# A change to a kernel

A Trainium2 kernel in Tile. Each change is traced through the code before it is run; then its result is given, and at the end why.

## The inputs

From the reference program:

~~~python
D_MODEL = 2048
BATCH = 1
SEQ = 512
DEPTH = 1
GRID_W = 64
CTX_LEN = 256
EPS = 1e-6
ATT_HEADS = 16
ATT_KV_HEADS = 4
HEAD_DIM = 64
D_ATT = ATT_HEADS * HEAD_DIM
D_KV = ATT_KV_HEADS * HEAD_DIM
WINDOW = 128
BLOCK = 128
ROPE_THETA = 10000.0
SSD_HEADS = 16
SSD_HEAD_DIM = 64
D_SSD = SSD_HEADS * SSD_HEAD_DIM
SSD_GROUPS = 4
SSD_HPG = SSD_HEADS // SSD_GROUPS
D_STATE = 128
D_XBC = D_SSD + 2 * SSD_GROUPS * D_STATE
CONV_W = 3
CHUNK = 128
D_MIX = D_ATT + D_SSD
N_IN = 2 * D_ATT + 2 * D_KV + D_SSD + D_XBC + 2 * SSD_HEADS
SPLIT_IDX = (D_ATT, D_ATT + D_KV, D_ATT + 2 * D_KV, 2 * D_ATT + 2 * D_KV, 2 * D_ATT + 2 * D_KV + D_SSD, 2 * D_ATT + 2 * D_KV + D_SSD + D_XBC, 2 * D_ATT + 2 * D_KV + D_SSD + D_XBC + SSD_HEADS)
_first_inputs = first_inputs
_narrow_inputs = first_inputs
CHUNK_2 = 64
NORM_EPS = 1e-6
A_HEADS = 12
A_HEAD_DIM = 64
A_WIDTH = A_HEADS * A_HEAD_DIM
DECAY_LORA = 96
ICLR_LORA = 96
VRES_LORA = 64
GATE_LORA = 256
A_GN_EPS = 64e-5
LRU_C = 8.0
def setup_inputs(seed=0):
    out = dict(first_inputs(seed))
    for name, value in second_inputs(seed + 1).items():
        if name != "x":
            out[name + "_2"] = value
    return out
def setup_inputs(seed=0):
    import zlib
    import numpy as np
    out = dict(_drawn_inputs(seed))
    spreads = {}
    factors = {'d_skip': 8.0}
    for name, (base, spread) in spreads.items():
        noise = np.random.default_rng([zlib.crc32(name.encode()), seed]).standard_normal(out[name].shape)
        drawn = base * np.exp(spread * noise) if base else spread * noise
        out[name] = jnp.asarray(drawn.astype(out[name].dtype))
    for name, factor in factors.items():
        out[name] = (out[name] * factor).astype(out[name].dtype)
    return out
~~~

## The kernel

This version passes the check below. Parts that the changes do not touch are left out, as marked.

~~~python
from contextlib import ExitStack
import numpy as np
import concourse.bass as bass
import concourse.tile as tile
from concourse import mybir
F32 = mybir.dt.float32
F32R = mybir.dt.float32r
BF16 = mybir.dt.bfloat16
AF = mybir.ActivationFunctionType
ALU = mybir.AluOpType
AX = mybir.AxisListType
PSUM = bass.MemoryType.PSUM
DRAM = bass.MemoryType.DRAM
D = 2048
NX = 512
NCTX = 256
KT = 16
TMP = 6
LX, LM, LA = 6, 5, 100
def shape_tables():
    f = np.float32
    p = np.arange(128)
# ... lines 23 to 39 left out
        at = (pos // 64 if d % 64 < 32 else pos % 64).astype(f)
# ... lines 41 to 62 left out
    t["invf"] = np.tile(inv, 4)[:, None].astype(f)
    lg = np.log1p(-np.exp2(-5.0 - np.arange(6, dtype=f))).astype(f)
    same = (p[:, None] // 64 == p[None, :] // 64)
# ... lines 66 to 81 left out
TABLES = shape_tables()
class Kernel:
    def __init__(self, tc, a, out):
        self.tc = tc
        self.nc = tc.nc
        self.a = a
        self.out = out
        self.n = 0
        self.fs = None
    def pool(self, name, bufs, **k):
        return self.tc.tile_pool(name=name, bufs=bufs, reuse_waits="tile", **k)
    def t(self, pool, shape, dt, tag):
        self.n += 1
        x = pool.tile(shape, dt, name=f"{tag}_{self.n}", tag=tag)
        return x
    def mm(self, out, l, r, start=True, stop=True, more=False):
        self.nc.tensor.matmul(out, lhsT=l, rhs=r, start=start, stop=stop, skip_group_check=more)
    def tr(self, out, x):
        n = x.shape[0]
        self.nc.tensor.transpose(out, x, self.ident[0:n, 0:n])
    def act(self, out, x, func, **k):
        self.nc.scalar.activation(out, x, func, **k)
    def tt(self, out, x, y, op, e=None):
        (e or self.nc.vector).tensor_tensor(out=out, in0=x, in1=y, op=op)
    def ts(self, out, x, s1, op0, s2=None, op1=None, e=None):
        e = e or self.nc.vector
        if s2 is None:
            e.tensor_scalar(out=out, in0=x, scalar1=s1, scalar2=None, op0=op0)
        else:
            e.tensor_scalar(out=out, in0=x, scalar1=s1, scalar2=s2, op0=op0, op1=op1)
    def stt(self, out, x, s, y, op0, op1):
        self.nc.vector.scalar_tensor_tensor(out=out, in0=x, scalar=s, in1=y, op0=op0, op1=op1)
    def split(self, h, l, x):
        self.nc.scalar.copy(h, x)
        self.tt(l, x, h.bitcast(F32), ALU.subtract)
# ... lines 117 to 153 left out
    def four(self, dt):
        return self.t(self.op, [128, 4, 512], dt, "op")
    def acc(self):
        return self.t(self.pa, [128, 512], F32, "acc")
    def psm(self):
        return self.t(self.pm, [128, 512], F32, "acc" if self.pm is self.pa else "psm")
    def columns(self, pool, specs, tag):
        nc = self.nc
        at = {}
# ... lines 163 to 188 left out
        return out, at
    def rsq(self, out, s, n, eps):
        self.ts(out, s, 1.0 / n, ALU.mult, eps, ALU.add)
        self.tt(out, out, self.mhalf[0:out.shape[0], 0:1].to_broadcast(list(out.shape)), ALU.pow, self.nc.gpsimd)
    def spread(self, ps, s, n):
        for i in range(n):
            self.mm(ps[:, i * 128:(i + 1) * 128], s[:, i:i + 1].to_broadcast([128, 128]), self.ident)
# ... lines 196 to 198 left out
            def pool(name, bufs, **k):
                return es.enter_context(self.pool(name, bufs, **k))
# ... lines 201 to 214 left out
    def constants(self):
        nc, c = self.nc, self.cst
        self.ones = self.t(c, [128, 128], F32, "ones")
        nc.vector.memset(self.ones, 1.0)
        self.mhalf = self.t(c, [128, 1], F32, "mhalf")
        nc.vector.memset(self.mhalf, -0.5)
    def table(self, pool, name):
        x = self.t(pool, list(TABLES[name].shape), F32, name)
        self.nc.scalar.dma_start(out=x, in_=self.a["table_" + name])
        return x
    def block1(self):
# ... lines 226 to 235 left out
        xs = [self.four(F32) for _ in range(3)]
        cs = [self.four(F32).rearrange("p j (s t) -> p (j s) t", s=2)]
        with self.pool("lead", 1) as lead, self.pool("lead2", 2) as lead2, self.pool("lead3", LX) as lead3, self.pool("wm", LM) as wmp:
# ... lines 239 to 259 left out
            for i in range(6):
                for q in range(4):
# ... lines 262 to 269 left out
                    nc.vector.tensor_copy(to[:, :, at * 128:(at + 1) * 128], v)
                    self.act(xr, xr, AF.Square, accum_out=s[:, i, q:q + 1])
            self.p1, self.q1 = self.columns(c, [
                ("b_mod", a["b_mod"][0], 128), ("norm_g", a["norm_g"][0], 128),
# ... lines 274 to 278 left out
            ], "p1")
            raw = self.t(dtp, [128, KT, 32], F32, "dtraw")
            nc.sync.dma_start(out=raw, in_=w_in[:, 5632:5664].rearrange("(k p) c -> p k c", p=128))
            self.dtw = self.t(dtp, [128, KT, 64], F32R, "dtw")
            self.split(self.dtw[:, :, 0:32], self.dtw[:, :, 32:64], raw)
            r = self.t(lead, [128, 6], F32, "r")
            nc.vector.tensor_reduce(out=r, in_=s, axis=AX.X, op=ALU.add)
            self.rsq(r, r, D, 1e-6)
            rx = self.t(lead, [128, NX + NCTX], F32, "rx")
            ps = self.psm()
# ... lines 289 to 301 left out
            def shifts(fg):
                return self.mod(wm, lead2, [fg * 512, D + fg * 512], wmp, 2, nc.sync)
            ahead = [shifts(0)]
            for fg in range(4):
                m = ahead.pop()
                h4, e4, l4 = self.four(F32R), self.four(F32R), self.four(F32R)
                for j in range(4):
# ... lines 309 to 316 left out
                    z = self.t(lead2, [128, NX + NCTX], F32, "z")
                    self.tt(z[:, 0:NX], xs[fg][:, j, :], rx[:, 0:NX], ALU.mult)
                    self.tt(z[:, NX:], cs[fg // 2][:, fg % 2 * 4 + j, :], rx[:, NX:], ALU.mult)
                    self.act(z[:, 0:NX], z[:, 0:NX], AF.Identity, scale=sc[:, 0:1], bias=sh[:, 0:1])
                    self.act(z[:, NX:], z[:, NX:], AF.Identity, scale=sc[:, 1:2], bias=sh[:, 1:2])
                    self.split(h4[:, j, :], l4[:, j, :], z[:, 0:NX])
                    self.split(e4[:, j, 0:NCTX], e4[:, j, NCTX:], z[:, NX:])
                    self.zx.append((h4[:, j, :], l4[:, j, :]))
                    self.zc.append((e4[:, j, 0:NCTX], e4[:, j, NCTX:]))
                if fg < 3:
                    ahead.append(shifts(fg + 1))
                if fg == 2:
                    with tc.issue_after(self.mod_load.ins):
                        for i in range(4):
                            nc.sync.dma_start(out=self.xT[i * 4:i * 4 + 4].rearrange("k p t -> p k t"), in_=xs[i])
                self.block(w_in, [(3584, 256), (4608, 128), (5120, 128)], KT, jobs, span=(fg * 4, fg * 4 + 4))
        for name in ("le", "ge", "gt", "lt", "rot"):
# ... lines 334 to 362 left out
    def ssd(self):
# ... lines 364 to 367 left out
        opc = self.zc
        with ExitStack() as es:
            p1 = es.enter_context(self.pool("ssc", 1))
            dtT = self.t(p1, [128, 6, 64], F32, "dtT")
# ... lines 372 to 381 left out
            self.psum_pools(4, 4)
            with self.pool("dt", 1) as pd:
                w = self.dtw
                bias = self.t(pd, [32, 2], F32, "dtb")
# ... lines 386 to 408 left out
                nc.vector.tensor_copy(ath, atr.bitcast(F32))
            self.dt_pool.__exit__(None, None, None)
            self.tt(atl, dtT[:, :, 32:64], ath, ALU.subtract)
            for i in range(2):
# ... lines 413 to 424 left out
            self.ts(self.p1[:, q:q + 64], self.p1[:, q:q + 64], 0.5, ALU.mult)
            with self.pool("ss1", 1) as s1, self.pool("ss2", 2) as s2, self.pool("ss4", 3) as self.p4, self.pool("gw", 2) as gw:
                for g in range(4):
                    self.ssd_group(g, first if g == 0 else None, pp, s1, s2, dtT, ath, atl, ex, wd, dsk)
                    self.gate_part(g, s1, gw)
                self.keys(pp)
    def conv3(self, P, u, n, f):
        q = self.q1
        w = [self.p1[:, q[s] + f:q[s] + f + 1] for s in ("conv_w0", "conv_w1", "conv_w2", "conv_b")]
        u = u[:, 0:n]
        self.ts(u, P[:, 0:n], w[0], ALU.mult, w[3], ALU.add)
        self.stt(u, P[:, 1:n + 1], w[1], u, ALU.mult, ALU.add)
        self.stt(u, P[:, 2:n + 2], w[2], u, ALU.mult, ALU.add)
        self.act(P[:, 0:n], u, AF.Tanh)
        self.stt(u, P[:, 0:n], 1.0, u, ALU.add, ALU.mult)
    def padded(self, pool, px, pc):
        nc = self.nc
        P = self.t(pool, [128, 772], F32, "P")
        nc.vector.memset(P[:, 0:1], 0.0)
        nc.vector.memset(P[:, 513:514], 0.0)
        nc.vector.memset(P[:, 770:771], 0.0)
        nc.scalar.copy(P[:, 1:513], px)
        if pc is not None:
            nc.vector.tensor_copy(P[:, 514:770], pc)
        return P
    def ssd_group(self, g, ready, pp, p1, p2, dtT, ath, atl, ex, wd, dsk):
# ... lines 451 to 461 left out
        XB = self.t(p1, [128, 6, 384], F32, "XB")
        us = []
        for j in range(2):
            u = self.t(p2, [128, 770], F32, "u")
            self.conv3(px[j], u, 769, 2 * g + j)
            us.append(u)
        for t in range(6):
            o = t * 128 + (1 if t >= 4 else 0)
# ... lines 470 to 491 left out
        def h4(v):
            return v.rearrange("p (h e) -> p h e", h=4)
        def added(t, dirs):
            XW = self.t(p1, [128, 2, 256], F32, "XW")
            for d in dirs:
                self.tt(h4(XW[:, d, :]), h4(XB[:, t, 0:256]),
                        wd[:, t, d * 16 + g * 4:d * 16 + g * 4 + 4].unsqueeze(2).to_broadcast([128, 4, 64]), ALU.mult)
            ps = self.psm()
            lo, hi = dirs[0] * 256, dirs[-1] * 256 + 256
            self.mm(ps[:, lo:hi], XB[:, t, 256:384], XW.rearrange("p d e -> p (d e)")[:, lo:hi])
            return ps
        def total(t, d):
            o = 64 + d * 16 + g * 4
            return ex[:, t, o:o + 4].unsqueeze(2).to_broadcast([128, 4, 64])
        S = [self.t(p1, [128, 2, 256], F32, f"S{c}") for c in range(4)]
# ... lines 507 to 522 left out
        XW = self.t(p1, [128, 2, 256], F32, "XW")
        self.tt(h4(XW[:, 0, :]), h4(S[1][:, 1, :]), total(1, 1), ALU.mult)
        self.tt(S[0][:, 1, :], S[0][:, 1, :], XW[:, 0, :], ALU.add)
        for c in range(4):
            tk = slice(c * 128, c * 128 + 128)
            seg = self.psm()
            for i, (mask, far, o) in enumerate(((self.le, self.gtr, 0), (self.ge, self.ltr, 16))):
                for v in (ath, atl):
                    A = self.t(self.p4, [128, 4, 128], F32R, "A")
                    for h in range(4):
                        nc.scalar.mul(A[:, h, :], mask, v[:, c, o + g * 4 + h:o + g * 4 + h + 1])
                    self.mm(seg, far, A.rearrange("p h l -> p (h l)"), start=(i == 0 and v is ath), stop=(i == 1 and v is atl))
            W = self.t(p1, [128, 4, 128], F32, "W")
            W2 = self.t(p2, [128, 4, 128], F32, "y")
# ... lines 537 to 543 left out
            E = self.t(p2, [128, 4, 128], F32, "E")
# ... lines 545 to 564 left out
    def silu2(self, out, x):
        self.act(out, x, AF.Tanh, scale=0.5)
        self.stt(out, out, 1.0, x, ALU.add, ALU.mult)
    def keys(self, pp):
# ... lines 569 to 584 left out
        for i in range(6):
            ops, tk = (opx, i) if i < 4 else (opc, i - 4)
            jobs.append((vs[i // 2][:, (i % 2) * 256:(i % 2) * 256 + 256], "t", (tk, 0), ops, i % 2 == 0, i % 2 == 1))
        self.block(w_in, [(1280, 256)], KT, jobs)
        for i in range(3):
# ... lines 590 to 610 left out
    def heads(self):
# ... lines 612 to 616 left out
        qr = [self.four(F32) for _ in range(2)]
        for f0, n in thirds:
            ps = [self.acc() for _ in range(n)]
            self.block(w_in, [(f0 * 128, n * 128)], KT, [(ps[j], "f", j * 128, opx, True, True) for j in range(n)])
            for j in range(n):
                nc.scalar.mul(qr[(f0 + j) // 4][:, (f0 + j) % 4, :], ps[j], 0.125)
        self.att_pool = self.pool("at1", 1)
        p1 = self.att_pool.__enter__()
        self.oT = self.t(p1, [128, 8, NX], F32, "oT")
        self.sqs = self.t(p1, [128, NX], F32, "sqs")
        self.sqa = self.t(p1, [128, NX], F32, "sqa")
        self.gate_pool = self.pool("at2g", 2)
        pg = self.gate_pool.__enter__()
        with self.pool("at0", 1) as p0, self.pool("at2", 2) as p2, self.pool("at3", 6) as p3:
            self.attend(qr, p0, p2, p3)
        for f0, n in thirds:
            ps = [self.acc() for _ in range(n)]
            self.block(w_in, [(2560 + f0 * 128, n * 128)], KT, [(ps[j], "f", j * 128, opx, True, True) for j in range(n)])
            for j in range(n):
                f = f0 + j
                y = self.t(pg, [128, NX], F32, "yr")
                nc.sync.dma_start(out=y, in_=self.ysd[f])
# ... lines 639 to 641 left out
                nc.sync.dma_start(out=self.ysd[f], in_=y)
                self.squares(self.sqs, y, f == 0, s)
        for f0, n in thirds:
            ps = [self.acc() for _ in range(n)]
            self.block(w_in, [(1536 + f0 * 128, n * 128)], KT, [(ps[j], "f", j * 128, opx, True, True) for j in range(n)])
            for j in range(n):
                f = f0 + j
                s = self.t(pg, [128, NX], F32, "sl")
                self.silu2(s, ps[j])
                o = self.oT[:, f, :]
                self.stt(o, s, 0.5, o, ALU.mult, ALU.mult)
                self.squares(self.sqa, o, f == 0, s)
    def squares(self, acc, x, first, s):
        if first:
            self.act(acc, x, AF.Square)
        else:
            self.act(s, x, AF.Square)
            self.tt(acc, acc, s, ALU.add)
    def token_rsq(self, pool, acc, n, eps, tag):
        ps = self.psm()
        for i in range(4):
            self.mm(ps[:, i:i + 1], acc[:, i * 128:(i + 1) * 128], self.ones[:, 0:1])
        r = self.t(pool, [128, 4], F32, tag)
        self.rsq(r, ps[:, 0:4], n, eps)
        return r
    def token_row(self, pool, r, tag):
        ps = self.psm()
        self.spread(ps, r, 4)
        R = self.t(pool, [128, NX], F32, tag)
        self.nc.vector.tensor_copy(R, ps)
        return R
    def rope(self, pool, out, x, cos, sin):
        ps = self.psm()
        self.mm(ps, self.rot, x)
        t = self.t(pool, [128, NX], F32, "ropet")
        self.tt(t, ps, sin, ALU.mult)
        self.tt(out, x, cos, ALU.mult)
        self.tt(out, out, t, ALU.add)
    def attend(self, qr, p0, p2, p3):
# ... lines 681 to 687 left out
        for m in (self.gt, self.lt):
            b = self.t(p0, [128, 128], BF16, f"far{len(far)}")
            self.ts(b, m, -1e30, ALU.mult)
            far.append(b)
        kr = [None, None]
        def prepare(kvh):
            kp, e = kvh // 2, kvh % 2
            V = self.t(p0, [128, 6, 64], F32, f"V{e}")
# ... lines 696 to 700 left out
            KH = self.t(p0, [128, NX + NCTX], F32R, f"KH{e}")
            KL = self.t(p0, [128, NX + NCTX], F32R, f"KL{e}")
# ... lines 703 to 707 left out
            QS = self.four(F32R)
# ... lines 709 to 719 left out
        for kvh in range(4):
            for qb in range(4):
                self.attend_block(kvh, qb, *ready[kvh], sink, identb, far, p0, p2, p3)
            if kvh < 2:
                ready.append(prepare(kvh + 2))
    def attend_block(self, kvh, qb, K, QS, V, sink, identb, far, p0, p2, p3):
        nc = self.nc
        KH, KL = K
        tk = slice(qb * 128, qb * 128 + 128)
        lo, hi = max(qb - 1, 0), min(qb + 1, 3)
        xs = list(range(lo, hi + 1))
        two = len(xs) == 3
        mx = self.t(p2, [128, 4], F32, "mx")
        sums = self.t(p2, [128, 2, 4], F32, "sums")
        def masked(ps, b):
            if b == qb:
                return
            self.mm(ps, identb, far[0] if b < qb else far[1], False, False)
        if two:
# ... lines 739 to 745 left out
            PX = self.t(p2, [128, 512], F32, "PX")
            nc.scalar.copy(PX, last)
            m2 = self.t(p2, [128, 4], F32, "m2")
            nc.vector.tensor_reduce(out=m2, in_=PX.rearrange("p (h k) -> p h k", h=4), axis=AX.X, op=ALU.max)
            self.tt(m2, m2, sink[:, kvh * 4:kvh * 4 + 4], ALU.max)
        else:
            m2 = sink[:, kvh * 4:kvh * 4 + 4]
        c = slice(256 + lo * 128, 512 + lo * 128)
        P = []
        for h in range(4):
# ... lines 756 to 759 left out
            self.mm(s[:, 256:512], qh, KH[:, c], False, False)
            for i, b in enumerate(xs[0:2]):
                masked(s[:, 256 + i * 128:384 + i * 128], b)
            self.mm(s[:, 256:512], qh, KL[:, c], False, True)
            m = mx[:, h:h + 1]
            nc.vector.tensor_reduce(out=m, in_=s, axis=AX.X, op=ALU.max)
            self.ts(m, m, m2[:, h:h + 1], ALU.max, -1.0, ALU.mult)
            p = self.t(p3, [128, 512], F32, "P")
            self.act(p, s, AF.Exp, bias=m, accum_out=sums[:, 0, h:h + 1])
            P.append(p)
            if two:
                p = PX[:, h * 128:h * 128 + 128]
                self.act(p, p, AF.Exp, bias=m, accum_out=sums[:, 1, h:h + 1])
        es = self.t(p2, [128, 4], F32, "es")
        self.tt(es, sink[:, kvh * 4:kvh * 4 + 4], mx, ALU.add)
# ... lines 775 to 784 left out
        for n in range(2 + len(xs)):
# ... lines 786 to 790 left out
            PT = self.t(p2, [128, 4, 128], F32, "PT")
            nc.scalar.copy(PT.rearrange("p h q -> p (h q)"), ps)
            for e in range(2):
                self.mm(o[e * 64:e * 64 + 64, 0:256], V[:, vb, :],
                        PT.rearrange("p (j e) q -> p e j q", e=2)[:, e], n == 0, n == len(xs) + 1)
        nc.scalar.copy(self.oT[:, kvh * 2:kvh * 2 + 2, tk], o[:, 0:256].rearrange("p (j q) -> p j q", j=2))
    def merge(self):
# ... lines 798 to 800 left out
        with self.pool("mg1", 1) as p1, self.pool("mg2", 2) as p2:
            for half, acc, g in ((1, self.sqs, "ssd_g"), (0, self.sqa, "att_g")):
                r = self.token_rsq(p1, acc, 1024, 1e-6, "r")
                R = self.token_row(p1, r, f"R{half}")
                for f in range(8):
# ... lines 806 to 816 left out
                    ops[half * 8 + f] = (h, l)
        self.gate_pool.__exit__(None, None, None)
        self.att_pool.__exit__(None, None, None)
        self.xg = self.t(self.dr, [KT, 128, NX], F32, "xgd")
        self.q1f = self.q1["fin_g"]
        self.z2 = []
        w = a["w_out"][0]
        self.scale_pool = self.pool("scales", 1, side="right")
        self.scales = self.scale_pool.__enter__()
        with self.pool("wo1", 1) as p1, self.pool("wo2", 2) as p2:
            s1 = self.t(p1, [128, NX], F32, "s1")
            s2 = self.t(p1, [128, NX], F32, "s2")
            for b in range(4):
# ... lines 830 to 835 left out
                for j in range(4):
# ... lines 837 to 839 left out
                    c = self.q1f + f
                    s = self.t(p2, [128, NX], F32, "sq")
                    self.squares(s1, x1, f == 0, s)
                    self.ts(x1, x1, self.p1[:, c:c + 1], ALU.mult)
                    self.squares(s2, x1, f == 0, s)
                    c = self.q1["norm1_g"] + f
                    self.ts(z[:, j, :], x1, self.p1[:, c:c + 1], ALU.mult)
                    self.split(h4[:, j, :], l4[:, j, :], z[:, j, :])
                    self.z2.append((h4[:, j, :], l4[:, j, :]))
                nc.sync.dma_start(out=self.xg[b * 4:b * 4 + 4].rearrange("k p t -> p k t"), in_=xr)
            c = self.scales
            r1 = self.token_rsq(c, s1, D, 1e-6, "r1")
            q = self.t(c, [128, 4], F32, "rq")
            self.tt(q, r1, r1, ALU.mult)
# ... lines 854 to 857 left out
            self.r12 = self.t(c, [128, 4], F32, "r12")
            self.rsq(self.r12, q, D, 1e-6)
            self.tt(self.r12, self.r12, r1, ALU.mult)
            self.r1 = r1
            self.R12 = self.token_row(c, self.r12, "R12")
    def mod(self, wm, pool, cols, raws, step, e):
        nc = self.nc
        ps = self.acc()
        for k in range(0, KT, step):
            raw = []
            for c0 in cols:
                w = self.t(raws, [128, step, 512], F32, "wm")
                self.mod_load = e.dma_start(out=w, in_=wm[k * 128:(k + step) * 128, c0:c0 + 512].rearrange("(k p) c -> p k c", p=128))
                raw.append(w)
            for kk in range(step):
                n = k + kk
                for i, w in enumerate(raw):
                    g = 32 * (i + 2 * (n % 2))
                    self.mm(ps[g:g + 32, :], self.cs[:, n, :], w[:, kk, :], start=(n < 2), stop=(n >= KT - 2))
# ... lines 877 to 884 left out
    def project2(self, strips, rows):
        n = len(rows)
        ps = [self.acc() for _ in range(n)]
        jobs, o = [], 0
        for j, (i, m) in enumerate(rows):
            jobs.append((ps[j][0:m], "f", o, self.z2, True, True))
            o += m
        self.block(self.a["w_in_2"][0], strips, KT, jobs)
        for j, (i, m) in enumerate(rows):
            t = self.t(self.st, [128, NX], F32, "st")
            self.tt(t[0:m], ps[j][0:m], self.R12[0:m], ALU.mult)
            self.nc.sync.dma_start(out=self.pr[i][0:m], in_=t[0:m])
    def block2(self):
# ... lines 898 to 901 left out
        LORA, R, K, V, XB, QC, KC = 0, 4, 10, 16, 22, 26, 29
        self.psum_pools(3, 1, 2, 2)
        with self.pool("st", 3) as self.st, self.pool("b2", 1) as self.b2:
# ... lines 905 to 909 left out
            mu = a["tshift_mu_2"][0]
            with self.pool("row", 1) as self.rowp:
                self.p2, self.q2 = self.columns(b2, [
                    ("mu", mu[0:2304], 128), ("mu_w", mu[2304:2400], 96), ("mu_a", mu[2400:2496], 96), ("mu_g", mu[2496:2752], 128),
# ... lines 914 to 933 left out
            self.ts(nl, self.p2[:, q:q + 4], -1.0, ALU.mult)
            with self.pool("spl", 1) as spl:
                self.softplus(spl, self.lam8, nl)
            self.ts(self.lam8, self.lam8, -8.0, ALU.mult)
            def pair(p):
                self.project2([(p * 128, 128), (768 + p * 128, 128), (1536 + p * 128, 128)],
                              [(R + p, 128), (K + p, 128), (V + p, 128)])
            def rows(c0, n, i):
                self.project2([(c0, n * 128)], [(i + j, 128) for j in range(n)])
            with self.pool("rw1", 1) as w1, self.pool("rw2", 2) as w2, self.pool("rwt", TMP) as wt:
                def scan(p):
                    self.pm = self.prp
                    P = self.rwkv_prep(p, w1, w2, wt, R, K, V)
                    self.pm = self.prs
                    self.rwkv_inverse(p, P, w1, w2)
                    self.rwkv_scan(p, P, w1, w2)
                    self.pm = self.pmx
# ... lines 951 to 961 left out
                scan(2)
                with self.pool("lru", 1) as lru:
                    self.lru(lru, XB)
                self.project2([(4032, 128), (4160, 256)], [(QC + 2, 128), (KC, 128), (KC + 1, 128)])
                pair(3)
                scan(3)
                self.values(lambda: self.project2([(4416, 128)], [(KC + 2, 128)]))
                with self.pool("ang", 1) as ang:
                    cos, sin = self.angles(ang, ang)
                    self.turned(ang, QC, KC, cos, sin)
                pair(4)
                scan(4)
                with self.pool("ret", 1) as ret:
                    self.retention(ret, QC, KC, [0, 1, 2])
                pair(5)
# ... lines 977 to 992 left out
    def psum_pools(self, na, nm, nx=0, ns=0):
        if self.psums:
            self.psums.close()
        self.psums = ExitStack()
        e = self.psums.enter_context
        self.pa = e(self.pool("pa", na, space=PSUM))
        self.pm = self.prp = e(self.pool("pm", nm, space=PSUM))
        if nx:
            self.pmx = e(self.pool("px", nx, space=PSUM))
        if ns:
            self.prs = e(self.pool("ps", ns, space=PSUM))
# ... lines 1004 to 1018 left out
    def shifted(self, wt, out, i, m, mu):
        nc = self.nc
        P = self.t(wt, [128, 520], F32, "tmp")
        nc.vector.memset(P[0:m, 0:1], 0.0)
        nc.sync.dma_start(out=P[0:m, 1:513], in_=self.pr[i][0:m])
        nc.scalar.mul(out, P[0:m, 1:513], self.mu1[0:m, mu:mu + 1])
        self.stt(out, P[0:m, 0:NX], self.p2[0:m, mu:mu + 1], out, ALU.mult, ALU.add)
    def sigmoid(self, out, x, bias=None):
        if bias is None:
            self.act(out, x, AF.Tanh, scale=0.5)
        else:
            self.act(out, x, AF.Tanh, scale=0.5, bias=bias)
        self.ts(out, out, 0.5, ALU.mult, 0.5, ALU.add)
    def rwkv_lora(self, wt, L):
# ... lines 1033 to 1035 left out
        for j in range(4):
# ... lines 1037 to 1044 left out
            if j < 2:
                self.lo.append(x)
            else:
                nc.sync.dma_start(out=self.gd[j - 2], in_=x)
    def tmp(self, wt):
        return self.t(wt, [128, 520], F32, "tmp")[:, 0:NX]
    def reload(self, wt, src):
        x = self.t(wt, [128, NX], F32, "rel")
        self.nc.sync.dma_start(out=x, in_=src)
        return x
    def rwkv_inverse(self, p, P, w1, w2):
        nc = self.nc
        M = P["M"].rearrange("p c h t -> p (c h) t")
# ... lines 1058 to 1062 left out
        A = big[64:128, 0:256].rearrange("p (i j) -> p i j", i=16)
        T = big[64:128, 256:512].rearrange("p (i j) -> p i j", i=16)
# ... lines 1065 to 1080 left out
        TQ = big[0:64, 1024:1536].rearrange("p (u t) -> p u t", u=16)
        X = big[0:64, 1536:2048].rearrange("p (u t) -> p u t", u=16)
# ... lines 1083 to 1108 left out
    def rwkv_prep(self, p, w1, w2, wt, R, K, V):
        nc, q, a = self.nc, self.q2, self.a
        def col(name, j=p):
            return self.p2[:, q[name] + j:q[name] + j + 1]
# ... lines 1113 to 1126 left out
        EC = self.t(wt, [128, 520], F32, "tmp").rearrange("p (c t) -> p c t", c=8)
# ... lines 1128 to 1131 left out
        PL = self.t(w2, [128, 8], F32, "PL")
# ... lines 1133 to 1141 left out
        self.ts(kk, k, col("k_k"), ALU.mult)
        sq = self.tmp(wt)
        self.act(sq, kk, AF.Square)
        ps = self.psm()
        for j in range(4):
            self.mm(ps[:, 2 * j:2 * j + 2], sq[:, j * 128:j * 128 + 128], self.half)
        rn = self.t(w2, [128, 8], F32, "rn")
        self.ts(rn, ps[:, 0:8], 1e-24, ALU.max)
# ... lines 1150 to 1156 left out
        BK = [self.t(w1, [128, 4, 2, 64], F32, f"BK{h}") for h in range(2)]
        KRt = self.four(F32)
        KR = KRt.rearrange("p a b -> p (a b)")[:, 0:1024].rearrange("p (c s t) -> p c s t", c=8, s=2)
        BKT = KRt.rearrange("p a b -> p (a b)")[:, 1024:2048].rearrange("p (c f) -> p c f", c=8)
        def ch(x):
            return x.rearrange("p (c t) -> p c t", c=8)
# ... lines 1163 to 1174 left out
        M = M4.rearrange("p a b -> p (a b)").rearrange("p (c h t) -> p c h t", c=8, h=2)
# ... lines 1176 to 1199 left out
        SV = self.t(w2, [128, 8, 128], F32, "SV")
# ... lines 1201 to 1206 left out
    def rwkv_scan(self, p, P, w1, w2):
# ... lines 1208 to 1217 left out
        XK = [P["big"][0:64, 1024:2048].rearrange("p (c h t) -> p c h t", c=4, h=2), self.t(w1, [64, 4, 2, 128], F32, "XK")]
# ... lines 1219 to 1225 left out
        for g in range(2):
# ... lines 1227 to 1235 left out
            for c in range(4):
                for h in range(2):
                    W = XK[g][:, c, h, 0:64]
# ... lines 1239 to 1245 left out
        S = self.t(w1, [128, 7, 64], F32, "S")
# ... lines 1247 to 1277 left out
        nc.sync.dma_start(out=self.ym[p], in_=y)
    def group_norm(self, pool, x, n, d, eps, tag, sq):
        nc = self.nc
        m = self.t(pool, [128, n], F32, tag + "m")
        v = self.t(pool, [128, n], F32, tag + "v")
        sq = sq.rearrange("p (n d) -> p n d", n=n)
        nc.vector.tensor_reduce(out=m, in_=x, axis=AX.X, op=ALU.add)
        self.ts(m, m, 1.0 / d, ALU.mult)
        self.tt(x, x, m.unsqueeze(2).to_broadcast([128, n, d]), ALU.subtract)
        self.act(sq, x, AF.Square)
        nc.vector.tensor_reduce(out=v, in_=sq, axis=AX.X, op=ALU.add)
        self.rsq(v, v, d, eps)
        self.tt(x, x, v.unsqueeze(2).to_broadcast([128, n, d]), ALU.mult)
    def lru(self, p, XB):
        nc, q, a = self.nc, self.q2, self.a
        def col(name, f):
            return self.p2[:, q[name] + f:q[name] + f + 1]
        for f in range(4):
            P = self.t(p, [128, 516], F32, "P")
# ... lines 1297 to 1303 left out
            for w, b in (("lru_wa_2", "ba"), ("lru_wx_2", "bx")):
                W = self.t(p, [128, 128], F32, "W")
# ... lines 1306 to 1311 left out
                self.sigmoid(t, ps, col(b, f))
                g.append(t)
            la, i = g
            self.tt(i, i, xc, ALU.mult)
# ... lines 1316 to 1324 left out
            nc.sync.dma_start(out=self.ym[6 + f], in_=h)
    def gates(self, strips, tiles):
        nc = self.nc
        n = len(tiles)
        ps = [self.acc() for _ in range(n)]
        self.block(self.a["w_in_2"][0], strips, KT, [(ps[j], "f", j * 128, self.z2, True, True) for j in range(n)])
        for j, f in enumerate(tiles):
            y = self.t(self.st, [128, NX], F32, "st")
            nc.sync.dma_start(out=y, in_=self.ym[6 + f])
# ... lines 1334 to 1336 left out
            if f < 4:
                c = 0.7978845608028654
                self.act(s, x, AF.Square)
                self.ts(s, s, 0.044715 * c, ALU.mult, c, ALU.add)
                self.tt(s, s, x, ALU.mult)
# ... lines 1342 to 1348 left out
    def angles(self, p, keep):
# ... lines 1350 to 1361 left out
        for name, off in (("cos2", np.pi / 2), ("sin2", 0.0)):
# ... lines 1363 to 1373 left out
            self.act(r, r, AF.Sin)
            out.append(r)
        return out
    def turned(self, p, QC, KC, cos, sin):
# ... lines 1378 to 1391 left out
    def retention(self, p, QC, KC, prs):
        nc, q, a = self.nc, self.q2, self.a
        for pr in prs:
# ... lines 1395 to 1398 left out
            SE = self.t(p, [128, 128], F32, "SE")
            nc.vector.memset(SE, 0.0)
            for t in range(4):
# ... lines 1402 to 1408 left out
                QZ = self.t(p, [128, 2, 128], F32, "QZ")
                QD = self.t(p, [128, 2, 128], F32, "QD")
# ... lines 1411 to 1421 left out
                SD = self.t(p, [128, 2, 128], F32, "s")
# ... lines 1423 to 1428 left out
                SO = self.t(p, [128, 128], F32, "SO")
                self.stt(SO, SE, cd, kv[:, 0:128], ALU.mult, ALU.add)
                o = self.psm()
                for h in range(2):
                    oc = slice(h * 128, h * 128 + 128)
                    self.mm(o[:, oc], SD[:, h, :], v[:, oc], h == 0, False)
                    self.mm(o[0:64, oc], QD[:, h, 0:64], SE, False, h == 1)
                    self.mm(o[64:128, oc], QD[:, h, 64:128], SO, False, h == 1)
                if t < 3:
                    SE = self.t(p, [128, 128], F32, "SE")
                    self.stt(SE, SO, cd, kv[:, 128:256], ALU.mult, ALU.add)
                ot = self.t(p, [128, 2, 128], F32, "ot")
                nc.scalar.copy(ot, o[:, 0:256].rearrange("p (h e) -> p h e", h=2))
                sq = self.t(p, [128, 256], F32, "s")
                self.group_norm(p, ot, 2, 128, 1e-5, "rg", sq)
                ps = self.psm()
                for h in range(2):
                    self.tr(ps[:, h * 128:h * 128 + 128], ot[:, h, :])
                s = self.t(p, [128, 2, 128], F32, "s")
                nc.scalar.copy(s, ps[:, 0:256].rearrange("p (h t) -> p h t", h=2))
                f = 10 + pr * 2
                nc.sync.dma_start(out=self.ym[f:f + 2, :, tk].rearrange("h p t -> p h t"), in_=s)
    def fast_operands(self, pool, za, zb, tiles):
        ta, tb = slice(0, 256), slice(256, 512)
        x5 = self.t(pool, [128, 4, 256], F32, "fx5")
        x6 = self.t(pool, [128, 4, 256], F32, "fx6")
        x7 = self.t(pool, [128, 4, 256], F32, "fx7")
        self.tt(x7, za[:, :, tb], zb[:, :, tb], ALU.subtract)
        self.tt(x5, za[:, :, ta], za[:, :, tb], ALU.subtract)
        self.stt(x6, zb[:, :, tb], -1.0, x5, ALU.mult, ALU.subtract)
        out = {}
        for i, x in ((1, za[:, :, ta]), (7, x7), (5, x5), (6, x6), (4, None), (3, zb[:, :, tb]), (2, zb[:, :, ta])):
            if i == 4:
                x = x7
                self.tt(x, zb[:, :, ta], x6, ALU.add)
            o = tiles()
            h, l = (o[:, k:k + 2, :].rearrange("p a (b t) -> p (a b) t", t=256) for k in (0, 2))
            self.split(h, l, x)
            out[i] = (h, l)
        return out
    def halves(self, raw, pools):
        pools.append(pools.pop(0))
        h = self.t(pools[0], [128, 2, 512], F32R, "wh")
        l = self.t(pools[0], [128, 2, 512], F32R, "wl")
        self.split(h, l, raw)
        return h, l
    def fast_group(self, srcs, X, rp, cp, wps, parts):
        nc, tc = self.nc, self.tc
        W = {}
        def load(name, u):
            n, k = {"a11": (0, 0), "a12": (0, 8), "a21": (1, 0), "a22": (1, 8)}[name]
            r = self.t(rp, [128, 2, 512], F32, "fr")
            k = (k + 2 * u) * 128
            nc.sync.dma_start(out=r, in_=srcs[n][k:k + 256].rearrange("(k p) c -> p k c", p=128))
            W[name, u] = r
            return r
        def chained(to, name, u):
            self.tt(W[to, u], W[to, u], W.get((name, u)) if (name, u) in W else load(name, u), ALU.add)
            return W[to, u]
        weight = {
            1: lambda u: load("a11", u), 7: lambda u: chained("a11", "a21", u), 5: lambda u: chained("a21", "a22", u),
            6: lambda u: chained("a11", "a22", u), 4: lambda u: W["a22", u], 3: lambda u: chained("a11", "a12", u),
            2: lambda u: W["a12", u],
        }
        ps = {}
        def part(i, u, opens):
            with tc.high_priority(self.ahead):
                h, l = self.halves(weight[i](u), wps)
            at = [(2 * u + kk, kk, t) for kk in range(2) for t in range(2)]
            for j, kk, t in at:
                xh, xl = (x[:, j % 4, t * 128:t * 128 + 128] for x in X[j // 4][i])
                self.mm(ps[i][:, t, :], xh, h[:, kk, :], opens and j == 0, False, not opens)
                self.mm(ps[i][:, t, :], xl, h[:, kk, :], False, False, not opens)
            for j, kk, t in at:
                xh = X[j // 4][i][0][:, j % 4, t * 128:t * 128 + 128]
                self.mm(ps[i][:, t, :], xh, l[:, kk, :], False, j == 7, not opens)
        def bank():
            return self.t(self.pp, [128, 2, 512], F32, "pp")
        def result(tag):
            return self.t(cp, [128, 2, 512], F32, tag)
        for p in parts:
            for i in (1, 7, 5):
                if i not in ps:
                    ps[i] = bank()
                for u in p:
                    part(i, u, True)
                if p[-1] == 3 and i == 1:
                    p1 = result("p1")
                    nc.scalar.copy(p1, ps[1])
                elif p[-1] == 3 and i == 7:
                    w7 = result("w7")
                    nc.scalar.copy(w7, ps[7])
                elif p[-1] == 3:
                    self.tt(w7, w7, ps[5], ALU.subtract)
        ps[6] = bank()
        for u in range(4):
            part(6, u, True)
        un = result("un")
        self.tt(un, ps[6], p1, ALU.add)
        self.tt(w7, w7, un, ALU.subtract)
        ps[4] = ps[7]
        for u in range(4):
            part(4, u, False)
        c21 = result("c21")
        self.tt(c21, ps[4], un, ALU.subtract)
        ps[3] = ps[5]
        for u in range(4):
            part(3, u, False)
        self.tt(un, ps[3], un, ALU.add)
        yield un, w7
        ps[2] = bank()
        for u in range(4):
            part(2, u, True)
        self.tt(p1, ps[2], p1, ALU.add)
        yield p1, c21
    def finish(self):
        tc, nc, a = self.tc, self.nc, self.a
        NC = 11
        ud = self.t(self.dr, [4 * NC, 128, NX], F32, "ud")
        x3d = self.t(self.dr, [4, 128, D], F32, "x3d")
        wg, wu, wd = a["ffn_w_gate_2"][0], a["ffn_w_up_2"][0], a["ffn_w_down_2"][0]
        with self.pool("ff0", 1) as f0:
            r3 = self.t(f0, [128, 4], F32, "r3")
            h3 = self.t(f0, [128, 4], F32, "h3")
            q3 = self.t(f0, [128, 4], F32, "q3")
            with self.pool("opx", 2) as opx:
                X = []
                made = [0]
                def tiles():
                    made[0] += 1
                    return self.four(F32R) if made[0] <= 12 else self.t(opx, [128, 4, 512], F32R, "opx")
                with self.pool("w21", 1) as p1, self.pool("w22", 2) as p2, self.pool("w23", 3) as p3:
                    s3 = self.t(p1, [128, NX], F32, "s3")
                    R1 = self.token_row(p1, self.r1, "R1")
                    za = None
                    for n, b in enumerate((0, 2, 1, 3)):
                        ps = [self.acc() for _ in range(4)]
                        self.block(a["w_out_2"][0], [(b * 512, 512)], KT, [(ps[j], "f", j * 128, self.ops2, True, True) for j in range(4)], 6)
                        xr = self.t(p1, [128, 4, NX], F32, "xr")
                        nc.sync.dma_start(out=xr, in_=self.xg[b * 4:b * 4 + 4].rearrange("k p t -> p k t"))
                        z = self.t(p3, [128, 4, NX], F32, "z3")
                        xs = self.t(p1, [128, 4, 512], F32, "xs")
                        for j in range(4):
                            f = b * 4 + j
                            x3 = xr[:, j, :]
                            self.tt(x3, x3, R1, ALU.mult)
                            self.tt(x3, x3, ps[j], ALU.add)
                            c = self.q1["norm2_g"] + f
                            self.ts(z[:, j, :], x3, self.p1[:, c:c + 1], ALU.mult)
                            s = self.t(p2, [128, NX], F32, "sq")
                            self.squares(s3, x3, n == 0 and j == 0, s)
                            pt = self.psm()
                            for t in range(4):
                                self.tr(pt[:, t * 128:t * 128 + 128], x3[:, t * 128:t * 128 + 128])
                            nc.scalar.copy(xs[:, :, j * 128:j * 128 + 128], pt.rearrange("p (t f) -> p t f", t=4))
                        nc.sync.dma_start(out=x3d[:, :, b * 512:b * 512 + 512].rearrange("t p f -> p t f"), in_=xs)
                        if n % 2 == 0:
                            za = z
                        else:
                            X.append(self.fast_operands(p1, za, z, tiles))
                    r = self.token_rsq(f0, s3, D, 1e-6, "r3s")
                    nc.vector.tensor_copy(r3, r)
                    self.ts(h3, r3, 0.5, ALU.mult)
                    self.tt(q3, r3, h3, ALU.mult)
                self.scale_pool.__exit__(None, None, None)
                self.raw_pool.__exit__(None, None, None)
                self.psums.close()
                self.psums = ExitStack()
                self.pp = self.psums.enter_context(self.pool("pp2", 3, space=PSUM))
                pt_ = self.psums.enter_context(self.pool("pt2", 2, space=PSUM))
                with self.pool("fr", 10, side="right") as rp, self.pool("fc", 1) as cp, self.pool("fu", 2) as up, self.pool("fw", 1) as fw:
                    wps = [self.wp2, self.wp2, fw]
                    for c in range(NC):
                        cs = slice(c * 512, c * 512 + 512)
                        parts = ((0, 1), (2, 3)) if c == 0 else ((0, 1, 2, 3),)
                        for half, (g, u) in zip((1, 0), self.fast_group((wg[:, cs], wu[:, cs]), X, rp, cp, wps, parts)):
                            pt = [self.t(pt_, [128, 512], F32, "pt") for _ in range(2)]
                            for t in range(2):
                                m = half * 2 + t
                                s = self.t(up, [128, 512], F32, "s")
                                self.act(s, g[:, t, :], AF.Tanh, scale=h3[:, m:m + 1])
                                self.stt(s, s, 1.0, g[:, t, :], ALU.add, ALU.mult)
                                self.stt(s, s, q3[:, m:m + 1], u[:, t, :], ALU.mult, ALU.mult)
                                for f in range(4):
                                    o = f % 2 * 256 + t * 128
                                    self.tr(pt[f // 2][:, o:o + 128], s[:, f * 128:f * 128 + 128])
                            for k in range(2):
                                v = self.t(up, [128, 2, 256], F32, "v")
                                nc.scalar.copy(v, pt[k].rearrange("p (f t) -> p f t", f=2))
                                f = c * 4 + k * 2
                                nc.sync.dma_start(out=ud[f:f + 2, :, half * 256:half * 256 + 256].rearrange("f p t -> p f t"), in_=v)
            self.raw_pool = self.pool("wq", 3, side="right")
            self.wp = self.raw_pool.__enter__()
            self.psum_pools(4, 4)
            with self.pool("ff1", 2) as p1, self.pool("ff2", 1) as p2:
                acc = self.t(p2, [128, 4, D], F32, "facc")
                for t in range(4):
                    nc.sync.dma_start(out=acc[:, t, :], in_=x3d[t])
                fg = self.t(p2, [128, D], F32, "fg")
                nc.sync.dma_start(out=fg, in_=a["final_norm_g_2"].rearrange("(o d) -> o d", o=1).to_broadcast([128, D]))
                def hidden(c):
                    u = self.four(F32)
                    nc.sync.dma_start(out=u, in_=ud[c * 4:c * 4 + 4].rearrange("f p t -> p f t"))
                    h4, l4 = self.four(F32R), self.four(F32R)
                    self.split(h4, l4, u)
                    return [(h4[:, j, :], l4[:, j, :]) for j in range(4)]
                def down(c, hs):
                    for b in range(4):
                        ps = [self.psm() for _ in range(4)]
                        self.block(wd[c * 512:c * 512 + 512], [(b * 512, 512)], 4,
                                   [(ps[t], "t", (t, 0), hs, True, True) for t in range(4)])
                        for t in range(4):
                            v = acc[:, t, b * 512:b * 512 + 512]
                            self.tt(v, v, ps[t], ALU.add)
                hs = [hidden(0), hidden(1)]
                for c in range(NC - 1):
                    down(c, hs[c])
                    if c + 2 < NC:
                        hs.append(hidden(c + 2))
                c = NC - 1
                W = []
                for b in range(4):
                    h4, l4 = self.four(F32R), self.four(F32R)
                    for k in range(0, 4, 2):
                        raw = self.t(self.wp, [128, 2, 512], F32, "raw")
                        nc.sync.dma_start(out=raw, in_=wd[c * 512 + k * 128:c * 512 + k * 128 + 256, b * 512:b * 512 + 512].rearrange("(k p) c -> p k c", p=128))
                        self.split(h4[:, k:k + 2, :], l4[:, k:k + 2, :], raw)
                    W.append((h4, l4))
                for t in range(4):
                    s4 = self.t(p1, [128, 4], F32, "s4")
                    tk = slice(t * 128, t * 128 + 128)
                    for b in range(4):
                        ps = self.psm()
                        for k in range(4):
                            xh, xl = hs[c][k]
                            self.mm(ps, xh[:, tk], W[b][0][:, k, :], k == 0, False)
                            self.mm(ps, xh[:, tk], W[b][1][:, k, :], False, False)
                            self.mm(ps, xl[:, tk], W[b][0][:, k, :], False, k == 3)
                        v = acc[:, t, b * 512:b * 512 + 512]
                        self.tt(v, v, ps, ALU.add)
                        j = self.t(p1, [128, 512], F32, "g")
                        self.act(j, v, AF.Square, accum_out=s4[:, b:b + 1])
                    r4 = self.t(p1, [128, 1], F32, "r4")
                    nc.vector.tensor_reduce(out=r4, in_=s4, axis=AX.X, op=ALU.add)
                    self.rsq(r4, r4, D, 1e-6)
                    for b in range(4):
                        o = slice(b * 512, b * 512 + 512)
                        self.stt(acc[:, t, o], acc[:, t, o], r4, fg[:, o], ALU.mult, ALU.mult)
                        nc.sync.dma_start(out=self.out[0, tk, o], in_=acc[:, t, o])
_OUTS = [((1, 512, 2048), "float32")]
def build(nc, inputs):
    arrays = {}
    aps = {}
    given = dict(inputs)
    given.update({"table_" + k: v for k, v in TABLES.items()})
    for name, v in given.items():
        v = np.ascontiguousarray(v)
        if v.size == 0:
            continue
        arrays[f"in_{name}_dram"] = v
        aps[name] = nc.dram_tensor(f"in_{name}_dram", v.shape, mybir.dt.from_np(v.dtype), kind="ExternalInput").ap()
    outs = []
    for i, (shape, dtype) in enumerate(_OUTS):
        outs.append(nc.dram_tensor(f"out_{i}_dram", shape, mybir.dt.from_np(np.dtype(dtype)), kind="ExternalOutput").ap())
    with tile.TileContext(nc, schedule_with_timeline_sim=True) as tc:
        Kernel(tc, aps, outs[0]).run()
    return arrays
def kernel(**inputs):
    import concourse.bacc as bacc
    from concourse.bass_utils import run_bass_kernel_spmd
    nc = bacc.Bacc("TRN2", target_bir_lowering=False, num_devices=1)
    arrays = build(nc, inputs)
    r = run_bass_kernel_spmd(nc, [arrays], core_ids=[0])
    return r.results[0]["out_0_dram"]
~~~

## The check

Each version is built for the chip and then run in the instruction-level simulator with its race detector on. The run must end, and the outputs must be finite and agree with the reference within bounds. A version can fail by a data race, a semaphore race, a deadlock, NaN or inf, wrong values, a read of memory that it has not written, or a refusal by the build. The simulator fills memory that was never written with NaN and refuses most reads of bytes that still belong to an earlier tile. Tile gives a tile its slot at its first write; tiles of one tag take their slots in the order in which the code first writes them, while other ready work may be reordered; a deadlock over slots is found when the kernel is built.

## Change 1, to the kernel above

~~~diff
--- before.py
+++ after.py
@@ -1472,12 +1472,17 @@
         l = self.t(pools[0], [128, 2, 512], F32R, "wl")
         self.split(h, l, raw)
         return h, l
+    def ring(self, pools):
+        def raw():
+            pools.append(pools.pop(0))
+            return self.t(pools[-1], [128, 2, 512], F32, "raw")
+        return raw
     def fast_group(self, srcs, X, rp, cp, wps, parts):
         nc, tc = self.nc, self.tc
         W = {}
         def load(name, u):
             n, k = {"a11": (0, 0), "a12": (0, 8), "a21": (1, 0), "a22": (1, 8)}[name]
-            r = self.t(rp, [128, 2, 512], F32, "fr")
+            r = rp()
             k = (k + 2 * u) * 128
             nc.sync.dma_start(out=r, in_=srcs[n][k:k + 256].rearrange("(k p) c -> p k c", p=128))
             W[name, u] = r
@@ -1558,7 +1563,7 @@
                     made[0] += 1
                     return self.four(F32R) if made[0] <= 12 else self.t(opx, [128, 4, 512], F32R, "opx")
                 with self.pool("w21", 1) as p1, self.pool("w22", 2) as p2, self.pool("w23", 3) as p3:
-                    s3 = self.t(p1, [128, NX], F32, "s3")
+                    s4 = self.t(p1, [128, 4, 4], F32, "s4")
                     R1 = self.token_row(p1, self.r1, "R1")
                     za = None
                     for n, b in enumerate((0, 2, 1, 3)):
@@ -1575,29 +1580,29 @@
                             self.tt(x3, x3, ps[j], ALU.add)
                             c = self.q1["norm2_g"] + f
                             self.ts(z[:, j, :], x3, self.p1[:, c:c + 1], ALU.mult)
-                            s = self.t(p2, [128, NX], F32, "sq")
-                            self.squares(s3, x3, n == 0 and j == 0, s)
                             pt = self.psm()
                             for t in range(4):
                                 self.tr(pt[:, t * 128:t * 128 + 128], x3[:, t * 128:t * 128 + 128])
                             nc.scalar.copy(xs[:, :, j * 128:j * 128 + 128], pt.rearrange("p (t f) -> p t f", t=4))
                         nc.sync.dma_start(out=x3d[:, :, b * 512:b * 512 + 512].rearrange("t p f -> p t f"), in_=xs)
+                        for t in range(4):
+                            self.act(self.t(p2, [128, 512], F32, "sq"), xs[:, t, :], AF.Square, accum_out=s4[:, t, n:n + 1])
                         if n % 2 == 0:
                             za = z
                         else:
                             X.append(self.fast_operands(p1, za, z, tiles))
-                    r = self.token_rsq(f0, s3, D, 1e-6, "r3s")
-                    nc.vector.tensor_copy(r3, r)
+                    nc.vector.tensor_reduce(out=r3, in_=s4, axis=AX.X, op=ALU.add)
+                    self.rsq(r3, r3, D, 1e-6)
                     self.ts(h3, r3, 0.5, ALU.mult)
                     self.tt(q3, r3, h3, ALU.mult)
                 self.scale_pool.__exit__(None, None, None)
-                self.raw_pool.__exit__(None, None, None)
                 self.psums.close()
                 self.psums = ExitStack()
                 self.pp = self.psums.enter_context(self.pool("pp2", 3, space=PSUM))
                 pt_ = self.psums.enter_context(self.pool("pt2", 2, space=PSUM))
-                with self.pool("fr", 10, side="right") as rp, self.pool("fc", 1) as cp, self.pool("fu", 2) as up, self.pool("fw", 1) as fw:
+                with self.pool("fr", 7, side="right") as fr, self.pool("fc", 1) as cp, self.pool("fu", 2) as up, self.pool("fw", 1) as fw:
                     wps = [self.wp2, self.wp2, fw]
+                    rp = self.ring([self.wp] * 3 + [fr] * 7)
                     for c in range(NC):
                         cs = slice(c * 512, c * 512 + 512)
                         parts = ((0, 1), (2, 3)) if c == 0 else ((0, 1, 2, 3),)
@@ -1617,8 +1622,6 @@
                                 nc.scalar.copy(v, pt[k].rearrange("p (f t) -> p f t", f=2))
                                 f = c * 4 + k * 2
                                 nc.sync.dma_start(out=ud[f:f + 2, :, half * 256:half * 256 + 256].rearrange("f p t -> p f t"), in_=v)
-            self.raw_pool = self.pool("wq", 3, side="right")
-            self.wp = self.raw_pool.__enter__()
             self.psum_pools(4, 4)
             with self.pool("ff1", 2) as p1, self.pool("ff2", 1) as p2:
                 acc = self.t(p2, [128, 4, D], F32, "facc")
~~~

### Trace

1. The diff, hunk by hunk.
 - New `ring(pools)`: a closure that rotates a list of pools and returns a `[128, 2, 512]` F32 tile of tag `raw` from the pool just rotated.
 - `load`: `r = rp()` replaces a tile of tag `fr` from one pool of 10.
 - `finish`: `s3` `[128, 512]` becomes `s4` `[128, 4, 4]`.
 - Per-feature squares through `squares(s3, ...)` go. Four ACT squares of `xs[:, t, :]` with `accum_out=s4[:, t, n:n + 1]` come.
 - `token_rsq` (4 matmuls into a `psm` bank) and the copy to `r3` become `tensor_reduce` plus `rsq` on `r3`.
 - `self.raw_pool.__exit__` goes, so `self.wp` stays open. Pool `fr` falls from 10 to 7, and the ring is `[self.wp] * 3 + [fr] * 7`.
 - The reopening of `wq` with 3 slots goes.

2. The statistics. `xs` is `[128 tokens, 4 token blocks, 512 features]`. The copy for `j` writes columns `j*128..j*128+127` of all four blocks, so after `j = 3` all 512 are written. Each `(t, n)` of `s4` gets one sum over 512 features: n = 0..3 covers b = 0, 2, 1, 3, so 16 of 16 columns are written. Reducing over axis X, the inner 4, gives `[128, 4]` with 2048 squares per token, which is what `D` in `rsq` divides by. Token block t lands in column t, as `h3[:, m:m + 1]` expects. Closed by `s4[:, t, n:n + 1]`.

3. Operands and engines of the new statistics. ACTIVATE reads SBUF, writes SBUF tile `sq` (2 slots, `[128, 512]`) and gives an accumulator output, which the ScalarE page of the Trainium skill lists. `rsq` works in place on `[128, 4]`, with `mhalf[0:128, 0:1]` broadcast to the same shape, and its GpSimd operand is in SBUF. `xs` has one slot. Its readers are now one DMA and four ACTs, all accessors of the tile, so the next `xs` waits for them. No fault here.

4. Pools and space. `raw_pool` was entered before `scale_pool` (`scale_pool` opens in `merge`, also on the right), and `self.scale_pool.__exit__` still runs first, so the stack order holds. Each raw tile is 2*512*4 = 4096 bytes per partition. Before, 10*4096 = 40960. Now 7*4096 for `fr`, plus `wp` held open. If `wp` has 3 slots, as the removed line `self.pool("wq", 3, side="right")` and the `* 3` both say, the sum is again 40960. The first opening of `wp` is in left-out lines. After the loop `self.wp` is used directly under tag `raw` with the same shape, so the removed reopening leaves no missing name.

5. How does the ring hand out slots? `pools.append(pools.pop(0))` followed by `pools[-1]` returns the element popped. Load number k (from 0) therefore uses `wp` when k mod 10 is 0, 1 or 2, and `fr` otherwise. The question is whether 3 slots and 7 slots, fixed by load number, serve what 10 common slots served.

6. Loads for c = 0, `parts = ((0, 1), (2, 3))`. Part (0, 1): i=1 loads a11 u0, u1 (numbers 0, 1); i=7 loads a21 u0, u1 (2, 3); i=5 loads a22 u0, u1 (4, 5). Part (2, 3): a11 u2, u3 (6, 7); a21 u2, u3 (8, 9); a22 u2, u3 (10, 11). Then 6 and 4 load nothing, and 3 loads a12 u0..u3 (12..15).
 `wp` tiles: 0 = a11u0, 1 = a11u1, 2 = a21u0, 10 = a22u2, 11 = a22u3, 12 = a12u0.

7. Lifetimes. a11 u is written or read in i = 1, 7 (`chained("a11", "a21", u)`), 6 (`chained("a11", "a22", u)`) and 3 (`chained("a11", "a12", u)`), so it ends at the split of i=3. a21 u ends at the split of i=5. a22 u is loaded in i=5, read in 6, and ends at the split of i=4 (`4: lambda u: W["a22", u]`).
 Total live at load 11: a11 four, a21u3, a22 four = 9. Ten common slots cover this; that count agrees with the passing version, whose load 11 could take any free slot. Its load 10 likewise did not need the slot of load 0.

8. The `wp` slots in order. Loads 0, 1, 2 fill the three. Load 10 (a22u2) takes the slot of a21u0, which is free after the split of part (5, 0). Load 11 (a22u3) must also come from `wp`. Its three slots hold a11u0, a11u1 and a22u2. `fr` at that point has a11u2, a11u3, a21u3, a22u0, a22u1 live, so two of its seven are free, but the ring does not send load 11 there.

9. Could reordering free one of the three before load 11? The `halves` splits are counted from 1: part (5, 3) is number 12, parts of 6 are 13..16, of 4 are 17..20, of 3 are 21..24. `wps` rotates with period 3 and `pools[0]` after rotation gives `wp2` for counts 1 and 0 mod 3, and `fw` for count 2 mod 3.
 - a22u2 ends at part (4, 2), number 19, a `wp2` tile of tag `wh`. Number 12, for part (5, 3), is also `wp2`, and its first write needs `W["a21", 3] + W["a22", 3]`, which is load 11. Tiles of a tag are first written in code order, so 19 comes after 12.
 - a11u0 ends at part (3, 0), number 21, `wp2`, behind 12 too. It also needs load 12 (a12u0), a `wp` tile of tag `raw` written after load 11.
 - a11u1 ends at part (3, 1), number 22, `wp2`, again behind 12.
 `tc.high_priority(self.ahead)` shifts priority, not the order in a tag. The cycle is: load 11 waits for a slot, every slot's release waits for a split behind number 12, number 12 waits for load 11.

10. Later chunks need no trace to decide, as chunk 0 already stops. A chunk in the form `(0, 1, 2, 3)` starting at ring position 0 would meet the same at its load 10, with a11u0..u2 all in `wp`.

11. Forecast. The statistics, operands, pool nesting and space hold. The ring ties tiles of unequal life to two small pools, and chunk 0's load of a22 u3 finds `wp` full of tiles that outlive it, on any schedule. This rests on `wp` having 3 slots; its first opening is left out, but the removed reopening and the ring's `* 3` agree. The likely outcome is a slot deadlock found while the kernel is built.

Verdict before the run: it deadlocks (chance of passing: 4 in 100).

### Result

The version deadlocked.

~~~text
DeadlockException: Deadlock detected!
Tile raw_3439_19703 (needed by I-19704, InstDMACopy from kernel.py::1487) is waiting for a slot of tag 'raw' of pool 'wp' (bufs=3); all of that tag's slots are held by raw_3402_19492, raw_3405_19510, raw_3436_19684.
Tile raw_3470_19918 (needed by I-19919, InstDMACopy from kernel.py::1487) is waiting for a slot of tag 'raw' of pool 'fr' (bufs=7); all of that tag's slots are held by raw_3416_19568, raw_3419_19587, raw_3422_19606, raw_3425_19624, raw_3432_19663, raw_3464_19880, raw_3467_19899.
Tile wh_3452_19795 (needed by I-19797, InstTensorCopy from kernel.py::115) is waiting for a slot of tag 'wh' of pool 'fw' (bufs=1); all of that tag's slots are held by wh_3445_19742.
If the tiles on a line above must be live at the same time, raise bufs= for their tag or give some of them another tag.
  line 1703, in kernel: arrays = build(nc, inputs)
  line 1696, in build: with tile.TileContext(nc, schedule_with_timeline_sim=True) as tc:
~~~

## Trying a fix

Step 9 found this cycle: raw_3439 is load 11 (a22u3), and wp's three holders 3402, 3405 and 3436 are a11u0, a11u1 and a22u2. The waits in 'fr' and 'fw' follow from it. The ring must choose pools by lifetime instead of load number.

~~~diff
--- before.py
+++ after.py
@@ -1473,8 +1473,8 @@
         self.split(h, l, raw)
         return h, l
-    def ring(self, pools):
-        def raw():
-            pools.append(pools.pop(0))
-            return self.t(pools[-1], [128, 2, 512], F32, "raw")
+    def ring(self, wp, fr):
+        def raw(name, u):
+            held = name == "a11" or (name, u) in (("a21", 3), ("a22", 0), ("a12", 3))
+            return self.t(fr if held else wp, [128, 2, 512], F32, "raw")
         return raw
     def fast_group(self, srcs, X, rp, cp, wps, parts):
@@ -1483,5 +1483,5 @@
         def load(name, u):
             n, k = {"a11": (0, 0), "a12": (0, 8), "a21": (1, 0), "a22": (1, 8)}[name]
-            r = rp()
+            r = rp(name, u)
             k = (k + 2 * u) * 128
             nc.sync.dma_start(out=r, in_=srcs[n][k:k + 256].rearrange("(k p) c -> p k c", p=128))
@@ -1603,5 +1603,5 @@
                 with self.pool("fr", 7, side="right") as fr, self.pool("fc", 1) as cp, self.pool("fu", 2) as up, self.pool("fw", 1) as fw:
                     wps = [self.wp2, self.wp2, fw]
-                    rp = self.ring([self.wp] * 3 + [fr] * 7)
+                    rp = self.ring(self.wp, fr)
                     for c in range(NC):
                         cs = slice(c * 512, c * 512 + 512)
~~~

In code order, fr holds at most four a11 tiles, a21u3 and a22u0: six of seven slots. In wp, a21u0..u2 give way to a22u1..u3 as the splits of i=5 release them, then a12u0..u2 follow. Chunk 0's two halves also peak at three in wp. Pool sizes stay unchanged, so no space is added. The residual risk is a later fault in the new statistics or the still-open pool, likely small because the trace found both sound. Chance of passing: 88 in 100.

The patched version passed the check.

The patched version passed, though it was not run on a chip. The patch cures the fault for the check: load 11 now waits only on splits that can run before it. `self.wp` stays open and `fr` keeps seven slots; the numbered rotation goes, and a free `fr` slot still cannot serve a `wp` load. "The ring must choose pools by lifetime" is too strong: ten common slots, as before the change, would also serve.

## Why change 1 failed

The rule is the check's statement that tiles of one tag are first written in code order: a slot whose release stands behind the waiting write cannot serve that write. What protected these lines before the change was `self.pool("fr", 10, side="right")`: nine raw tiles are live with load 11, and any free slot of the ten could serve it.

On a chip. The build stops while the instructions are being ordered, so no program exists and nothing reaches a chip.

The trace in hindsight. The forecast was right. Steps 8 and 9 decided it, and they hold. Step 4's slot count for `self.wp` rested on left-out lines; the message's `bufs=3` settles it. Its opening order of `raw_pool` and `scale_pool` also rested on left-out lines; the patched version keeps `self.wp` open in the same way and passes, which agrees with it. Step 10's later chunk under the rotation was not run. The statistics of steps 2 and 3 stand unchanged in the patched version.

To carry over. When one pool's slots are divided into several pools, list the tiles each pool holds at every load with their last readers; a total that fits does not help when every slot of the assigned pool is held by a tile whose release stands behind the waiting write.
